# A change to a kernel

A Trainium2 kernel in Tile. Each change is traced through the code before it is run; then its result is given, and at the end why.

## The inputs

From the reference program:

~~~python
D_MODEL = 1024
BATCH = 1
SEQ = 128
DEPTH = 1
DEC_BATCH = 1
DEC_SEQ = 1024
PAST_LEN = 128
GRID_W = 64
MIX_WIDTH = D_MODEL
LRU_WIDTH = MIX_WIDTH // 2
LRU_BLOCKS = 8
LRU_BLOCK_W = LRU_WIDTH // LRU_BLOCKS
LRU_CONV_WIDTH = 4
LRU_CONV_PAD_LEFT = 2
LRU_C = 8.0
RET_WIDTH = MIX_WIDTH - LRU_WIDTH
RET_HEADS = 4
RET_HEAD_DIM = RET_WIDTH // RET_HEADS
RET_CHUNK = 128
IN_WIDTH = 2 * LRU_WIDTH + 4 * RET_WIDTH
FFN_HIDDEN = ((8 * D_MODEL // 3 + 127) // 128) * 128
FFN_CONV_WIDTH = 3
N_MOD = 6
EPS = 1e-6
kernel_name = 'hymba_rglru_retention_convffn_dit_step'
~~~

The reference program's inputs, by name, type and shape:

~~~text
x_prompt: float32 [1, 128, 1024]
x_sample: float32 [1, 1024, 1024]
state_lru_fw: float32 [1, 1, 512]
state_lru_bw: float32 [1, 1, 512]
state_ret_fw: float32 [1, 1, 4, 128, 128]
state_ret_bw: float32 [1, 1, 4, 128, 128]
c: float32 [1, 1024]
c_ctx: float32 [1024]
norm1_w: float32 [1, 1024]
w_mod: float32 [1, 1024, 6144]
b_mod: float32 [1, 6144]
w_in: float32 [1, 1024, 3072]
lru_conv_w: float32 [1, 4, 512]
lru_conv_b: float32 [1, 512]
lru_wa_fw: float32 [1, 8, 64, 64]
lru_ba_fw: float32 [1, 512]
lru_wx_fw: float32 [1, 8, 64, 64]
lru_bx_fw: float32 [1, 512]
lru_lambda_fw: float32 [1, 512]
lru_wa_bw: float32 [1, 8, 64, 64]
lru_ba_bw: float32 [1, 512]
lru_wx_bw: float32 [1, 8, 64, 64]
lru_bx_bw: float32 [1, 512]
lru_lambda_bw: float32 [1, 512]
ret_decay_fw: float32 [1, 4]
ret_decay_bw: float32 [1, 4]
ret_gn_w: float32 [1, 512]
w_out: float32 [1, 1024, 1024]
norm2_w: float32 [1, 1024]
ffn_w_gate: float32 [1, 1024, 2816]
ffn_w_up: float32 [1, 1024, 2816]
ffn_conv_w: float32 [1, 3, 3, 2816]
ffn_conv_b: float32 [1, 2816]
ffn_w_down: float32 [1, 2816, 1024]
final_norm_w: float32 [1024]
~~~

## The kernel

This version passes the check below. Parts that the changes do not touch are left out, as marked.

~~~python
import numpy as np
import concourse.bass as bass
import concourse.tile as tile
from concourse import mybir
F32 = mybir.dt.float32
F32R = mybir.dt.float32r
BF16 = mybir.dt.bfloat16
AF = mybir.ActivationFunctionType
ALU = mybir.AluOpType
MUL, ADD, SUB = ALU.mult, ALU.add, ALU.subtract
D = 1024
T = 1152
NB = 3
BW = 384
NT = 9
KD = 8
LW = 512
FH = 2816
NF = 22
EPS = 1e-6
U = T
HW = U + 16
EV, A0, AD, ND2 = 150, 4, 8, 4
P_N1, P_N2, P_CW, P_CB, P_GB, P_LAM, P_H0, P_GN = 0, 8, 16, 32, 36, 52, 385, 68
P_BM, P_FW, P_FB, P_NE, P_DL, P_C, P_BG = 72, 104, 302, 324, 352, 353, 369
NP = 393
SEQ = ('c1 m0 p0 x0 h0 m1 x1 h1 m2 x2 w1 c0 m3 x3 m4 x4 w2 m5 x5 l0 m6 x6 w3 p1 m7 x7 | '
       'y0 s0 t1 y1 s1 t2 l1 y2 s2 t3 y3 s3 t4 y4 s4 t5 y5 s5 t6 y6 s6 t7 y7 s7 t8 t0')
WARM, NU, CD = 4, 14, 1
PIN0 = True
PIN1 = False
PINH = True
PINS = False
G0 = 0
ND = (0, 6)
CPIN = ()
M0 = 9
FB = (6, 0, 1)
EXTRA = ((4, 'l', 0), (20, 'g', 0))
PA, PB = (), ()
PINL = True
PRE = (10, 300, 100)
PM = [(m, k) for m in (1, 2, 3) for k in range(0, 8, 2)]
TORD = (1, 2, 3, 0, 4, 5, 6, 7, 8)
ORDER = ("R0 L0 R0 L0 R0 L0 R0 R0 R1 L1 L0 R1 R0 L1 L1 R1 R1 R1 R1 L2 "
         "R2 L1 R2 L2 R2 R3 L2 R2 R2 R2 R3 L3 R3 R3 L3 R3 L3 R3 L2 L3")
FIRST = (0, 12, 16, 8)
class Rot:
    def __init__(self, views):
        self.v, self.i = views, -1
    def __call__(self):
        self.i += 1
        return self.v[self.i % len(self.v)]
def body(tc, I, O):
    nc = tc.nc
    V, S, G, PE, Q = nc.vector, nc.scalar, nc.gpsimd, nc.tensor, nc.sync
    from contextlib import ExitStack
    ctx = ExitStack()
    with ctx:
        cp_ = ctx.enter_context(tc.tile_pool(name="cst", bufs=1))
        wp = ctx.enter_context(tc.tile_pool(name="wp", bufs=1))
        hp = ctx.enter_context(tc.tile_pool(name="hp", bufs=16))
        pp = ctx.enter_context(tc.tile_pool(name="pp", bufs=1, space=bass.MemoryType.PSUM))
        dp = ctx.enter_context(tc.tile_pool(name="dp", bufs=1, space=bass.MemoryType.DRAM))
        ps = pp.tile([128, 8, 512], F32, name="ps")
        ysc = dp.tile([NT, KD, 128, 128], F32, name="ysc")
        x2sc = dp.tile([NT, 128, D], F32, name="x2sc")
        rvec = dp.tile([2, 4, 128], F32, name="rvec")
        tvec = dp.tile([4, 256], F32, name="tvec")
        mrow = dp.tile([2, 2, D], F32, name="mrow")
        hsc = dp.tile([6, 128, D], F32, name="hsc")
        asc = dp.tile([NF, 128, T], F32, name="asc")
        def new(n):
            uid[0] += 1
            return cp_.tile([128, n], F32, name="c%d" % uid[0])
        uid = [0]
        ident, par = new(128), new(NP)
        Ac2, Bc2 = new(16), new(16)
        stat, mh = new(32), new(8)
        nlru, b1c, gcol = new(8), new(16), new(16)
        def wr():
            return wp.tile([128, 1024], F32, name="wr", tag="wr", bufs=4)
        def wh():
            return wp.tile([128, 1024], F32R, name="wh", tag="wh", bufs=3)
        def wl():
            return wp.tile([128, 1024], F32R, name="wl", tag="wl", bufs=3)
        def wg():
            return wp.tile([128, 1024], F32, name="wg", tag="g", bufs=2)
        def wt():
            return wp.tile([128, 1024], F32, name="wt", tag="wt", bufs=2)
        def ht_(n=U, dt=F32R, name="h", h0=0):
            return hp.tile([128, HW], dt, name=name, tag="h")[:, h0:h0 + n]
        pj = tc.tile_pool(name="pj", bufs=1)
        pq = pj.__enter__()
        def u_(name, n=U, dt=F32):
            return pq.tile([128, n], dt, name=name, tag="u", bufs=NU)
        def t_(name, n, bufs):
            return pq.tile([128, n], F32, name=name, tag=name, bufs=bufs)
        Ac1, Bc1, rcol, ecol, negsp, halfsp, mc = (
            t_(n, w, 1) for n, w in (("Ac1", 16), ("Bc1", 16), ("rcol", 28), ("ecol", 28), ("negsp", 8), ("halfsp", 8), ("mc", 64)))
        def pc(o, n=1):
            return par[:, o:o + n]
        hh = [ht_(U + 2, name="hh", h0=HW - U - 2) for _ in range(KD)]
        hl = [ht_(U + 2, name="hl", h0=HW - U - 2) for _ in range(KD)]
        def b3(v):
            return v.rearrange("p (b n) -> p b n", b=NB)
        def psg(b0):
            return ps[:, b0:b0 + NB, 0:BW]
        gb = Rot([0, 3])
        sbk = Rot([6, 7])
        def mm(out, l, r, start, stop):
            PE.matmul(out, l, r, start=start, stop=stop, skip_group_check=True)
        after, last_load = None, [None]
        def prep(src, n=1024, new=None):
            with tc.high_priority(offset=PREP):
                raw, h, l = (a()[:, :n] for a in new or (wr, wh, wl))
                with tc.issue_after(after) if after else ExitStack():
                    last_load[0] = Q.dma_start(raw, src)
                S.activation(h, raw, AF.Copy)
                G.tensor_tensor(l, raw, h.bitcast(F32), SUB)
            return h, l
        def cols(b, shift):
            return slice(b * BW, (b + 1) * BW) if not shift else slice(0 if b == 0 else 2 + b * BW, 2 + (b + 1) * BW)
        def gemm_T(b0, w, xh, xl, shift=False):
            h, l = (a.rearrange("p (k m) -> p k m", m=128) for a in w)
            nk = len(xh)
            for k in range(nk):
                for i, (a, x) in enumerate(((h, xh), (h, xl), (l, xh))):
                    for b in range(NB):
                        o = slice(2 if shift and b else 0, BW + 2 if shift else BW)
                        mm(ps[:, b0 + b, o], a[:, k, :], x[k][:, cols(b, shift)],
                           k == 0 and i == 0, k == nk - 1 and i == 2)
        def mj():
            return pq.tile([128, D], BF16, name="mj")
        def order():
            return tc.issue_after(after) if after else ExitStack()
        def crow_load(c):
            with order():
                ld = Q.dma_start(crow[c], I["crow"][:, c * D:(c + 1) * D].to_broadcast([128, D]))
            S.activation(crow[c], crow[c], AF.Silu)
            return ld
        xs, xb, msc, msh = {}, {}, {}, {}
        def x_load(k):
            xs[k] = u_("xs")[:, BW:]
            with order():
                return Q.dma_start(xs[k], I["xt"][k, :, BW:])
        def y_load(k):
            xb[k] = t_(*YT[k])
            with order():
                return Q.dma_start(xb[k], I["xt"][k, :, :BW])
        def mod_load(k):
            msc[k] = wg() if k % 2 else wr()
            with order():
                return Q.dma_start(msc[k], I["wm"][0, k])
        def shift_load(k):
            msh[k] = wr()
            with order():
                return Q.dma_start(msh[k], I["wms"][k])
        def tok_load(t):
            raw = wg()
            with order():
                ld = Q.dma_start(raw, I["x"][t * 128:(t + 1) * 128])
            S.activation(raw, raw, AF.Square, accum_out=stat[:, t:t + 1])
            return ld
        def par_load(i):
            with order():
                return Q.dma_start(ident, I["ident"]) if i else Q.dma_start(par, I["par"])
        YT = [(n, BW, c) for n, c in (("kb", 2), ("qf", 1), ("qb", 1), ("am", 1), ("kb", 2), ("qf", 1), ("qb", 1), ("am", 1))]
# ... lines 169 to 178 left out
        PREP = 0
        wf, wf0, wx = [], [], []
        def wf_load(p, v=slice(0, D)):
            if v.start == 0:
                wf0.append(u_("wraw")[:, :D])
            with order():
                return Q.dma_start(wf0[p][:, v], I["wfirst"][p, :, v])
        def half_load(i):
            return wf_load(0, slice(i * 512, (i + 1) * 512))
        def wf_prep(k):
            p, v = k // 2, slice(k % 2 * 512, (k % 2 + 1) * 512)
            if k % 2 == 0:
                wf.append((wh(), wl()) if p < 3 else (u_("wf", D, F32R), u_("wf", D, F32R)))
            h, l = (a[:, v] for a in wf[p])
            S.activation(h, wf0[p][:, v], AF.Copy)
            tc.keep_in_program_order(V.tensor_tensor(l, wf0[p][:, v], h.bitcast(F32), SUB))
        def wl_load(i):
            raw = wr()
            wx.append(raw)
            with order():
                return Q.dma_start(raw, I["win"][EXTRA[i][0]])
        def wx_prep(i):
            h, l = u_("wf", D, F32R), u_("wf", D, F32R)
            wf.append((h, l))
            S.activation(h, wx[i], AF.Copy)
            tc.keep_in_program_order(V.tensor_tensor(l, wx[i], h.bitcast(F32), SUB))
        def loads(seq):
            nonlocal after
            for a in seq.split():
                ld = {"w": wf_load, "m": mod_load, "s": shift_load, "x": x_load, "y": y_load, "c": crow_load,
                      "p": par_load, "l": wl_load, "h": half_load, "t": tok_load}[a[0]](int(a[1])) or last_load[0]
                after = ld.ins
# ... lines 211 to 236 left out
        def cond(v, k):
            return v.rearrange("p (c k) -> p c k", c=2)[:, :, k]
# ... lines 239 to 252 left out
        SS = u_("ss")
        def scale(k, c, pin=False):
            mod_dot(Ac1, k, msc[k], crow, mj(), pin, cs=(c,), pool=(0,) if k in PA else ())
            a = Ac1[:, 8 * c + k:8 * c + k + 1]
            S.activation(a, a, AF.Identity, bias=nb[:, k:k + 1], scale=pc(P_N1 + k))
        def shift(k):
            mod_dot(Bc1, k, msh[k], crow, mj(), pool=(0,) if k in PB else ())
            sh, bm = cond(Bc1, k), pc(P_BM + 8 + k)
            S.activation(hh[k][:, 0:2], sh, AF.Identity, bias=bm)
            V.scalar_tensor_tensor(hl[k][:, 0:2], sh, bm, hh[k][:, 0:2].bitcast(F32), ADD, SUB)
        def modulate(k, c, src, lo, hi, pin=False):
            sc = Ac1[:, 8 * c + k:8 * c + k + 1]
            h = hh[k][:, 2 + lo:2 + hi]
            S.activation(h, src, AF.Copy, scale=sc)
            i = V.scalar_tensor_tensor(hl[k][:, 2 + lo:2 + hi], src, sc, h.bitcast(F32), MUL, SUB)
            if pin:
                tc.keep_in_program_order(i)
        def norm(blks, b):
            n = len(blks)
            t0, nt = 3 * blks[0], 3 * n
            ss, rs = stat[:, t0:t0 + nt], stat[:, 16 + t0:16 + t0 + nt]
            V.tensor_scalar(ss, ss, 1.0 / D, EPS, MUL, ADD)
            G.tensor_tensor(rs, ss, mh[:, 0:1].to_broadcast([128, nt]), ALU.pow)
            r = SS[:, t0 * 128:(t0 + nt) * 128]
            V.tensor_tensor(r.rearrange("p (t i) -> p t i", i=128), ident[:, None, :].to_broadcast([128, nt, 128]),
                            rs[:, :, None].to_broadcast([128, nt, 128]), MUL)
            for i, blk in enumerate(blks):
                mm(ps[:, b + i, 0:BW], ones, SS[:, blk * BW:(blk + 1) * BW], True, True)
            S.activation(r.rearrange("p (b n) -> p b n", b=n), ps[:, b:b + n, 0:BW], AF.Copy)
        def m_const(i, kind, c, src):
            d = mc[:, 2 * i:2 * i + 2]
            S.activation(d, src, AF.Copy, scale=128.0 ** -0.5 if kind == "k" else 1.0)
            if kind != "x":
                return [d]
            e = mc[:, 48 + 2 * c:50 + 2 * c]
            V.tensor_scalar(e, d, pc(P_CW + 8 + c), pc(P_CB + c), MUL, ADD)
            return [e, d]
        def m_func(kind, c):
            f = {"l": AF.Gelu_apprx_tanh, "g": AF.Silu}.get(kind, AF.Identity)
            sc = 128.0 ** -0.5 if kind == "k" else 1.0
            return ((f, pc(P_CW + 8 + c)), (f, 1.0)) if kind == "x" else ((f, sc),)
        def m_finish(kind, c, dst, cs, pin=False):
            for e, (d, (f, sc)) in enumerate(zip(dst, m_func(kind, c))):
                for n, v in enumerate((slice(0, 128), slice(128, T))):
                    i = S.activation(d[:, v], dst[-1][:, v], f, bias=cs[e][:, n:n + 1], scale=sc)
                    if pin:
                        tc.keep_in_program_order(i)
        def w_first(j, k):
            if j >= 4:
                return [v[:, k * 128:(k + 1) * 128] for v in wf[j]]
            return [v.rearrange("p (k j m) -> p k j m", k=2, j=4)[:, k % 2, j] for v in wf[k // 2]]
        def part(k, js, blks, bank, by_tile):
            prod = [(j, i, w, x) for j in js for i, (w, x) in enumerate(zip((0, 0, 1), (hh, hl, hh)))]
            prod = [p + (blk,) for p in (prod if by_tile else sorted(prod, key=lambda q: q[1])) for blk in blks]
            for j, i, w, x, blk in sorted(prod, key=lambda q: (q[1], q[4])) if k == 0 and len(blks) == 2 else prod:
                mm(ps[:, bank(j, blk), 2 if blk else 0:BW + 2], w_first(j, k)[w], x[k][:, cols(blk, True)],
                   k == 0 and i == 0, k == KD - 1 and i == 2)
        def sample(k):
            for lo, hi in ((BW, 2 * BW), (2 * BW, T)) if k == 0 else ((BW, T),):
                modulate(k, 1, xs[k][:, lo - BW:hi - BW], lo, hi, PINH)
        def block0(k):
            modulate(k, 0, xb[k][:, 0:128], 0, 128)
            modulate(k, 1, xb[k][:, 128:], 128, BW)
            shift(k)
# ... lines 317 to 334 left out
        FK = tuple(zip(FIRST, "xkvq", (0,) * 4)) + EXTRA
        def raw_out(i, b):
            S.activation(early[i][-1][:, BW:].rearrange("p (b n) -> p b n", b=2), ps[:, b:b + 2, 2:BW + 2], AF.Copy)
# ... lines 338 to 397 left out
        def mod_bg(m, k, dst, rows, junk, raw, pin=False):
            with tc.issue_after(after) if after and m < 4 else ExitStack():
                Q.dma_start(raw, I["wm"][m, k])
            mod_dot(dst, k, raw, rows, junk, pin, pool=(0,) if (m, k) in PM else ())
        def mod_gate(g, grow):
            for c in range(2):
                v = gcol[:, 8 * c:8 * c + 8]
                V.tensor_tensor(v, v, pc(P_BG + 8 * g, 8), ADD)
            b = 3 if g else sbk()
            PE.transpose(ps[0:16, b, 0:128], gcol, ident)
            S.activation(grow[0:16, 0:128], ps[0:16, b, 0:128], AF.Copy)
            Q.dma_start(mrow[g].rearrange("c (k n) -> (c k) n", n=128), grow[0:16, 0:128])
        todo = [(m, k) for m in (1, 2, 3) for k in range(KD)]
# ... lines 411 to 420 left out
        def lru(c):
# ... lines 422 to 432 left out
            gw = [a.rearrange("p (g m) -> p g m", m=128) for a in wgt]
            def gate(i, dst):
                g = gb()
                gemm_T(g, (gw[0][:, i, :], gw[1][:, i, :]), [xh], [xl])
                S.activation(b3(dst), psg(g), AF.Sigmoid, bias=pc(P_GB + 4 * i + c))
# ... lines 438 to 473 left out
        def ret(h):
            RK, = mtile(12 + h, "k", h)
            yield
            RV, = mtile(16 + h, "v", h)
            yield
            RVN, RSB, RSF = (u_(n) for n in ("rvn", "rsb", "rsf"))
# ... lines 480 to 488 left out
            SB, SF = (v[:, 0:1024].rearrange("p (c e) -> p c e", e=128) for v in (RSB, RSF))
# ... lines 490 to 529 left out
            RQ, = mtile(8 + h, "q", h)
            yield
            RG, = mtile(20 + h, "g", h)
            yield
            for blk in range(3):
# ... lines 535 to 560 left out
                var, rstd = gsc[:, 0:3], gsc[:, 3:6]
                V.tensor_scalar(var, ag[:, :, 1], EPS, None, ADD)
                G.tensor_tensor(rstd, var, mh[:, 0:3], ALU.pow)
                for i in range(3):
                    V.tensor_scalar(tl(on, i), ps[:, bo, i * 128:(i + 1) * 128], bnag[:, 2 * i:2 * i + 1],
                                    rstd[:, i:i + 1], SUB, MUL)
                b = sbk()
                for i in range(3):
                    PE.transpose(ps[:, b, i * 128:(i + 1) * 128], tl(on, i), ident)
                sl = slice(blk * BW, (blk + 1) * BW)
                V.scalar_tensor_tensor(RG[:, sl], ps[:, b, 0:BW], pc(P_GN + h), RG[:, sl], MUL, MUL)
                Q.dma_start(ysc[3 * blk:3 * blk + 3, 2 * h + 1].rearrange("t p i -> p t i"),
                            RG[:, sl].rearrange("p (t i) -> p t i", i=128))
            yield
        gens = {"LR"[i] + str(c): f(c) for c in range(4) for i, f in enumerate((lru, ret))}
        for i, g in enumerate(ORDER.split()):
            PREP = PRE[1] if i >= PRE[0] else PRE[2]
            next(gens[g])
            if i >= M0:
                mod_step()
        assert not todo
        Q.dma_start(O["nlru"], nlru)
        mod_gate(0, t_("so", 128, 1))
        g1 = [wg(), wg()]
        pj.__exit__(None, None, None)
        fpc = tc.tile_pool(name="fp", bufs=1)
        fp = fpc.__enter__()
        xb0 = [fp.tile([128, KD, BW], F32R, name="xb%d" % i) for i in range(2)]
        xq = {q: [fp.tile([128, 4, BW], F32R, name="x%s%d" % (q, i)) for i in range(2)] for q in ("11", "21", "22")}
        woh = [ht_(D, name="woh") for _ in range(KD)]
        wol = [ht_(D, name="wol") for _ in range(KD)]
        Y = {}
        def y_load(t, part):
            if part == 0:
                Y[t] = (wh(), wl())
            y, (h, l) = wr(), Y[t]
            sl = slice(0, 768) if part == 0 else slice(768, 1024)
            ks = slice(0, 6) if part == 0 else slice(6, 8)
            Q.dma_start(y[:, sl].rearrange("p (k i) -> p k i", i=128), ysc[t, ks].rearrange("k p i -> p k i"))
            S.activation(h[:, sl], y[:, sl], AF.Copy)
            V.tensor_tensor(l[:, sl], y[:, sl], h[:, sl].bitcast(F32), SUB)
        def wo_prep(k):
            raw = wr()
            Q.dma_start(raw, I["wout"][k])
            S.activation(woh[k], raw, AF.Copy)
            G.tensor_tensor(wol[k], raw, woh[k].bitcast(F32), SUB)
        def nat(pair, xh, xl, w_h, w_l, first, last, hs=(0, 1)):
            for h in hs:
                for i, (a, w) in enumerate(((xh, w_h), (xh, w_l), (xl, w_h))):
                    mm(ps[:, pair + h, :], a, w[:, h * 512:(h + 1) * 512], first and i == 0, last and i == 2)
        def y_mm(t, k, pair):
            h, l = Y[t]
            sl = slice(k * 128, (k + 1) * 128)
            nat(pair, h[:, sl], l[:, sl], woh[k], wol[k], k == 0, k == KD - 1)
        def x_row(t):
            xv = wr()
            Q.dma_start(xv, I["x"][t * 128:(t + 1) * 128])
            return xv
        def post(t, pair):
            xv = x_row(t)
            tm = wt()
            c = 0 if t == 0 else 1
            V.tensor_tensor(tm.rearrange("p (h n) -> p h n", h=2), ps[:, pair:pair + 2, :],
                            g1[c].rearrange("p (h n) -> p h n", h=2), MUL)
            V.tensor_tensor(xv, xv, tm, ADD)
            Q.dma_start(x2sc[t], xv)
            ss, rs = stat[:, t:t + 1], stat[:, 16 + t:17 + t]
            S.activation(tm, xv, AF.Square, accum_out=ss)
            V.tensor_scalar(ss, ss, 1.0 / D, EPS, MUL, ADD)
            G.tensor_tensor(rs, ss, mh[:, 0:1], ALU.pow)
            V.tensor_scalar(tm, xv, rs, None, MUL)
            ht = fp.tile([128, KD, 128], F32, name="ht", tag="ht")
            for q in range(2):
                b = sbk()
                for i in range(4):
                    k = 4 * q + i
                    PE.transpose(ps[:, b, i * 128:(i + 1) * 128], tm[:, k * 128:(k + 1) * 128], ident)
                for i in range(4):
                    k = 4 * q + i
                    S.activation(ht[:, k], ps[:, b, i * 128:(i + 1) * 128], AF.Identity,
                                 bias=Bc2[:, 8 * c + k:8 * c + k + 1], scale=Ac2[:, 8 * c + k:8 * c + k + 1])
            sl = slice(t % 3 * 128, (t % 3 + 1) * 128)
            parts = {0: ((xb0, ht),), 1: ((xq["11"], ht[:, 0:4]), (xq["21"], ht[:, 4:8])), 2: ((xq["22"], ht[:, 4:8]),)}
            for (xh, xl), src in parts[t // 3]:
                V.tensor_copy(xh[:, :, sl], src)
                V.tensor_tensor(xl[:, :, sl], src, xh[:, :, sl].bitcast(F32), SUB)
            if 3 <= t < 8:
                Q.dma_start(hsc[t - 3].rearrange("p (k i) -> p k i", i=128), ht)
            return ht
        pr = Rot([0, 2, 4, 0, 2, 4, 2, 4, 0])
        for c in range(2):
            Q.dma_start(g1[c], mrow[0, c:c + 1].to_broadcast([128, D]))
        pairs = {}
        for t in range(3):
            pairs[t] = pr()
            y_load(t, 0)
        for k in range(6):
            wo_prep(k)
            for t in range(3):
                y_mm(t, k, pairs[t])
        wo_prep(6)
        wo_prep(7)
        for t in range(3):
            y_load(t, 1)
            for k in (6, 7):
                y_mm(t, k, pairs[t])
            post(t, pairs[t])
        WO = (3, 6, 4, 7, 5, 8)
        y_load(WO[0], 0)
        for j, t in enumerate(WO[:-1]):
            p_ = pr()
            y_load(WO[j + 1], 0)
            y_load(t, 1)
            for k in range(KD):
                y_mm(t, k, p_)
            post(t, p_)
        p_ = pr()
        y_load(8, 1)
        gr, ga = [], [fp.tile([128, U], F32, name="ga")]
        pu, p1_ = fp.tile([128, 4 * BW], F32, name="pu"), Rot([0, 3])
        bw = lambda v, j: v[:, j * BW:(j + 1) * BW]
        X = {q: [[v[:, k] for k in range(4)] for v in xq[q]] for q in xq}
        X0 = [[v[:, k] for k in range(KD)] for v in xb0]
        psf = ps.rearrange("p b n -> p (b n)")
        cvp = psf[:, 0:U]
        reg = Rot([ps[:, b, 0:BW] for b in range(3, 8)])
        rs3 = lambda v: v[:, 128:].rearrange("p (r c) -> p r c", c=64)
        class Pinned:
            def __init__(self, e):
                self.e = e
            def __getattr__(self, op):
                f = getattr(self.e, op)
                return lambda *a, **k: tc.keep_in_program_order(f(*a, **k))
        v_, s_, g_, pe_ = (Pinned(e) for e in (V, S, G, PE))
        v3 = lambda v: v.rearrange("p (k m) -> p k m", m=128)
        def sw():
            return (wp.tile([128, 1024], F32R, name="sh", tag="g", bufs=2),
                    wp.tile([128, 1024], F32R, name="sl", tag="wt", bufs=2))
        class Mat:
            def __init__(self, p, m, raws=None):
                self.p, self.m, self.raw, self.w = p, m, [], {}
                for r in raws or (None, None):
                    self.load(r)
            def load(self, r=None):
                self.raw.append(wr() if r is None else r)
                Q.dma_start(self.raw[-1], I["wffn"][2 * self.p + len(self.raw) - 1, self.m])
            @property
            def d(self):
                return gr[2 * self.m:2 * self.m + 2]
            def split(self, name, raw):
# ... lines 711 to 714 left out
                for (o, i) in raw:
                    s_.activation(h[:, o], i, AF.Copy)
                for (o, i) in raw:
                    g_.tensor_tensor(l[:, o], i, h[:, o].bitcast(F32), SUB)
                f = [v3(v) for v in (h, l)]
                a, b = ([v[:, 4 * j:4 * j + 4] for v in f] for j in range(2))
                self.w.update({"n1": dict(n1=f, a11=a, a12=b), "n2": dict(n2=f, a22=b), "s12": dict(s1=a, s2=b),
                               "s43": dict(s4=a, s3=b)}[name])
            def n1(self):
                self.split("n1", [(slice(0, 1024), self.raw[0])])
            def n2(self):
                self.split("n2", [(slice(0, 1024), self.raw[1])])
            def sums(self, j):
                a11, a12, a21, a22 = (r[:, i * 512:(i + 1) * 512] for r in self.raw for i in range(2))
                if j == 0:
                    self.s = fp.tile([128, D], F32, name="s12", tag="ht")
                s1, s2 = self.s[:, :512], self.s[:, 512:]
                for o, x, y, op in (((s1, a21, a22, ADD), (s2, s1, a11, SUB)), ((a11, a11, a21, SUB), (a12, a12, s2, SUB)))[j]:
                    g_.tensor_tensor(o, x, y, op)
            def sums_in_place(self):
                a11, a12, a21, a22 = (r[:, i * 512:(i + 1) * 512] for r in self.raw for i in range(2))
                for o, x, y, op in ((a22, a21, a22, ADD), (a21, a11, a21, SUB), (a11, a22, a11, SUB), (a12, a12, a11, SUB)):
                    g_.tensor_tensor(o, x, y, op)
                self.s = None
            def s12(self):
                a, b = self.raw
                self.split("s12", [(slice(0, 1024), self.s)] if self.s is not None else
                           [(slice(0, 512), b[:, 512:]), (slice(512, 1024), a[:, :512])])
            def s43(self):
                a, b = self.raw
                self.split("s43", [(slice(0, 512), a[:, 512:]),
                                   (slice(512, 1024), a[:, :512] if self.s is not None else b[:, :512])])
            def prod(self, o, w, x, first):
                w = self.w[w]
                nk = len(x[0])
                for k in range(nk):
                    for i, (a, b) in enumerate(((0, 0), (0, 1), (1, 0))):
                        pe_.matmul(o, w[a][:, k, :], x[b][k], start=first and k == 0 and i == 0,
                                   stop=k == nk - 1 and i == 2, skip_group_check=True)
            def b0(self, j):
                o = reg()
                self.prod(o, "n%d" % (j + 1), X0, True)
                s_.activation(bw(self.d[j], 0), o, AF.Copy)
            def p1(self):
                self.A = reg()
                self.prod(self.A, "a11", X["11"], True)
                self.f = tmp(p1_())
                s_.activation(self.f, self.A, AF.Copy)
            def p2(self):
                self.prod(self.A, "a12", X["21"], False)
                s_.activation(bw(self.d[0], 1), self.A, AF.Copy)
            def p6(self):
                self.B = reg()
                self.prod(self.B, "s2", X["t2"], True)
                self.u = tmp(1)
                v_.tensor_tensor(self.u, self.f, self.B, ADD)
            def p5(self):
                self.C = reg()
                self.prod(self.C, "s1", X["t1"], True)
            def r5(self):
                self.v = tmp(2)
                v_.tensor_tensor(self.v, self.f, self.C, ADD)
            def p7(self):
                self.prod(self.B, "s3", X["t3"], False)
                v_.tensor_tensor(bw(self.d[1], 2), self.v, self.B, ADD)
            def p3(self):
                self.prod(self.C, "s4", X["22"], False)
                v_.tensor_tensor(bw(self.d[0], 2), self.u, self.C, ADD)
            def p4(self):
                self.prod(self.B, "a22", X["t4"], False)
                v_.tensor_tensor(bw(self.d[1], 1), self.f, self.B, ADD)
        def tmp(i):
            return bw(pu, i)
        class Conv:
            def __init__(self, n):
                self.n, self.g, self.u, self.o = n, gr[n % 2], gr[2 + n % 2], ga[n % 2]
                self.j = iter([(j, c) for j in range(9) if j != 4 for c in range(1 + (j // 3 == 1))])
            def center(self):
                n = self.n
                s_.activation(cvp, self.g, AF.Identity, bias=pc(P_FB + n), scale=pc(P_FW + 9 * n + 4))
            def taps(self, n):
                gs, cs, g = rs3(self.g), rs3(cvp), self.g
                for j, c in [next(self.j) for _ in range(n)]:
                    dr, dc = j // 3 - 1, j % 3 - 1
                    wt_ = pc(P_FW + 9 * self.n + j)
                    if c:
                        o = cvp[:, max(0, -dc):128 - max(0, dc)]
                        v_.scalar_tensor_tensor(o, g[:, max(0, dc):128 - max(0, -dc)], wt_, o, MUL, ADD)
                        continue
                    rl, rh, cl, ch = max(0, -dr), 16 - max(0, dr), max(0, -dc), 64 - max(0, dc)
                    o = cs[:, rl:rh, cl:ch]
                    v_.scalar_tensor_tensor(o, gs[:, rl + dr:rh + dr, cl + dc:ch + dc], wt_, o, MUL, ADD)
            def gelu(self):
                s_.activation(self.o, cvp, AF.Gelu_apprx_tanh)
            def gated(self):
                v_.tensor_tensor(self.o, self.o, self.u, MUL)
                Q.dma_start(asc[self.n], self.o)
        dw = []
        def w_down(e=g_):
            raw = wr()
            h, l = (wh(), wl()) if len(dw) % 5 < 3 else sw()
            Q.dma_start(raw, I["wdown"][len(dw) % NF])
            s_.activation(h, raw, AF.Copy)
            e.tensor_tensor(l, raw, h.bitcast(F32), SUB)
            dw.append((h, l))
        def a_prep(i):
            a = at()
            raw, h, l = (bw(a, j) for j in range(3))
            Q.dma_start(raw.bitcast(F32), asc[i % NF][:, i // NF * BW:(i // NF + 1) * BW])
            s_.activation(h, raw.bitcast(F32), AF.Copy)
            v_.tensor_tensor(l, raw.bitcast(F32), h.bitcast(F32), SUB)
            ah.append((h, l))
        ah = []
        class Down:
            n1 = n2 = staticmethod(w_down)
            def s43(self):
                for i in range(A0):
                    a_prep(i)
                w_down()
            def __getattr__(self, a):
                return lambda *x: None
        def matrix(M, nx, cA, cB, m):
            if m:
                cA.center()
            else:
                cA.gated()
                cB.taps(5)
            nx.n1()
            nx.sums(0)
            M.b0(0)
            if m:
                cA.taps(5)
            M.p1()
            if not m:
                cB.gelu()
            M.p6()
            if m:
                cA.taps(5)
            else:
                cB.gated()
            M.p5()
            M.r5()
            nx.s12()
            if m:
                cA.gelu()
            M.p2()
            if m:
                cB.center()
            nx.n2()
            nx.sums(1)
            M.p7()
            if m:
                cB.taps(4)
            M.b0(1)
            M.p3()
            if m:
                cB.taps(1)
            nx.s43()
            M.p4()
        Ma = Mat(0, 0)
        Ma.n1()
        Ma.n2()
        Mb = Mat(0, 1, [wr()])
        for k in range(KD):
            y_mm(8, k, p_)
        gr += [ht_(dt=F32, name="gr") for _ in range(3)]
        t123 = [[ht_(name="t") for _ in range(2)] for _ in range(4)]
        t4 = [ht_(name="t") for _ in range(3)]
        gr.insert(0, ht_(dt=F32, name="gr"))
        ga.append(ht_(dt=F32, name="ga"))
        def xt(T, hl):
            return [bw(t123[k][hl], T - 1) if T < 4 else bw(t4[hl], k) if k < 3 else bw(t4[2], hl) for k in range(4)]
        X.update({"t%d" % T: [xt(T, hl) for hl in range(2)] for T in range(1, 5)})
        def t_sum(i, a, b):
            a, b = (v.rearrange("p (k i) -> p k i", i=128) for v in (a, b))
            tt = [v[:, BW:].rearrange("p (k q i) -> p k q i", q=3, i=128) for v in gr[2:4]]
            r4 = gr[1][:, BW:BW + 512].rearrange("p (k i) -> p k i", i=128)
            for j, t in enumerate(tt):
                f, g = slice(2 * j, 2 * j + 2), slice(4 + 2 * j, 6 + 2 * j)
                V.tensor_tensor(t[:, :, 0], b[:, f], a[:, f], SUB)
                V.tensor_tensor(t[:, :, 1], b[:, g], t[:, :, 0], SUB)
                V.tensor_tensor(t[:, :, 2], b[:, g], b[:, f], SUB)
                V.tensor_tensor(r4[:, f], a[:, g], t[:, :, 1], SUB)
            return i, tt, r4
        def t_split(i, tt, r4):
            sl = slice(i * 128, (i + 1) * 128)
            for k in range(4):
                src = tt[k // 2][:, k % 2]
                h, l = (v.rearrange("p (q n) -> p q n", n=BW)[:, :, sl] for v in t123[k])
                S.activation(h, src, AF.Copy)
                V.tensor_tensor(l, src, h.bitcast(F32), SUB)
            for v, ks in ((t4[0:2], slice(0, 3)), ((t4[2], t4[2][:, BW:]), slice(3, 4))):
                h, l = (a[:, :(ks.stop - ks.start) * BW].rearrange("p (k n) -> p k n", n=BW)[:, :, sl] for a in v)
                S.activation(h, r4[:, ks], AF.Copy)
                V.tensor_tensor(l, r4[:, ks], h.bitcast(F32), SUB)
        def h_load(t, v):
            with tc.high_priority(offset=300):
                Q.dma_start(v, hsc[t - 3])
            return v
        Ma.b0(0)
        Ma.b0(1)
        t0 = t_sum(0, h_load(3, ga[0][:, :D]), h_load(6, pu[:, BW:BW + D]))
        Mb.n1()
        Mb.load(ga[0][:, :D])
        ht8 = post(8, p_).rearrange("p k i -> p (k i)")
        h4, h7, h5 = h_load(4, wg()), h_load(7, wg()), h_load(5, ga[1][:, :D])
        Ma.p1()
        Ma.p2()
        Ma.sums_in_place()
        Mb.n2()
        Mb.b0(0)
        Mb.b0(1)
        Mb.b0 = lambda j: None
        t_split(*t0)
        t_split(*t_sum(1, h4, h7))
        t_split(*t_sum(2, h5, ht8))
        Ma.s12()
        Ma.s43()
        Ma.p6()
        Ma.p5()
        Ma.r5()
        Ma.p7()
        Mb.sums(0)
        Mb.s12()
        Mb.sums(1)
        Ma.p3()
        Mb.s43()
        Ma.p4()
        at = Rot([v for k in t123 for v in k] + t4)
        for p in range(NF // 2):
            cA, cB = Conv(2 * p), Conv(2 * p + 1)
            Ma = Mat(p + 1, 0) if p + 1 < NF // 2 else Down()
            matrix(Mb, Ma, cA, cB, 1)
            if p + 1 < NF // 2:
                Mb = Mat(p + 1, 1)
                matrix(Ma, Mb, cA, cB, 0)
        fpc.__exit__(None, None, None)
        p2 = ctx.enter_context(tc.tile_pool(name="p2", bufs=1))
        n_ = lambda name, bufs=1, dt=F32: p2.tile([128, D], dt, name=name, tag=name, bufs=bufs)
        hv = lambda v: v.rearrange("p (h n) -> p h n", n=512)
        crow = g2 = fnw = None
        def out_tile(t, pair):
            halves = 2 if t == NT - 1 else 1
            ss, rs = stat[:, t:t + 1], stat[:, 16 + t:17 + t]
            part = stat[:, 30:32]
            xv = n_("xv", 3)
            Q.dma_start(xv, x2sc[t])
            dst = O["yp"] if t == 0 else O["ys"][(t - 1) * 128:t * 128]
            tm, sq = n_("tm", 3), n_("sq")
            w = D // halves
            for h in range(halves):
                sl = slice(h * w, (h + 1) * w)
                with tc.high_priority(offset=EV):
                    V.tensor_tensor(hv(tm[:, sl]), ps[:, pair + h * (halves - 1):pair + h + 3 - halves, :],
                                    hv(g2[0 if t == 0 else 1][:, sl]), MUL)
                    V.tensor_tensor(tm[:, sl], tm[:, sl], xv[:, sl], ADD)
                S.activation(sq[:, sl], tm[:, sl], AF.Square, scale=1.0 / 32,
                             accum_out=ss if halves == 1 else part[:, h:h + 1])
            if halves > 1:
                V.scalar_tensor_tensor(ss, part[:, 0:1], EPS, part[:, 1:2], ADD, ADD)
            else:
                V.tensor_scalar(ss, ss, EPS, None, ADD)
            G.tensor_tensor(rs, ss, mh[:, 0:1], ALU.pow)
            for h in range(halves):
                sl = slice(h * w, (h + 1) * w)
                V.scalar_tensor_tensor(tm[:, sl], tm[:, sl], rs, fnw[:, sl], MUL, MUL)
                Q.dma_start(dst[:, sl], tm[:, sl])
        mw = []
        for i in range(A0, AD):
            a_prep(i)
        w_down()
        cA.gated()
        cB.taps(5)
        pairs = ((6, 4, 0), (2, 6, 4), (0, 2, 6))
        def d_mm(g, n, i, hs=(0, 1)):
            h, l = (v[:, i * 128:(i + 1) * 128] for v in ah[g * NF + n])
            nat(pairs[g][i], h, l, *dw[g * NF + n], n == 0, n == NF - 1, hs)
        for g in range(3):
            for n in range(NF):
                j = g * NF + n
                if j + AD < 3 * NF:
                    a_prep(j + AD)
                if j not in (1, 2) and len(dw) < 3 * NF:
                    w_down(v_)
                for i in range(2 if j < 3 else 0 if j >= 3 * NF - ND2 else 3):
                    d_mm(g, n, i)
                if j == 3 * NF - 1:
                    for i, hs in ((0, (0, 1)), (1, (0, 1)), (2, (0,)), (2, (1,))):
                        for m in range(NF - ND2, NF):
                            d_mm(g, m, i, hs)
                        if hs[-1]:
                            out_tile(3 * g + i, pairs[g][i])
                if j == 2:
                    cB.gelu()
                    cB.gated()
                    for m in range(3):
                        d_mm(g, m, 2)
                        if m < 2:
                            w_down(v_)
                if j == 3:
                    crow = [n_("crow", 2) for c in range(2)]
                    for c in range(2):
                        crow_load(c)
                if 4 <= j < 12:
                    mw.append(n_("mw", 3))
                    Q.dma_start(mw[-1], I["wm"][4, j - 4])
                if 6 <= j < 14:
                    mod_dot(gcol, j - 6, mw[j - 6], crow, n_("mj2", 1, BF16), True)
                if j == 16:
                    mod_gate(1, n_("sq"))
                    g2 = [n_("g2", 2), n_("g2", 2)]
                    for c in range(2):
                        Q.dma_start(g2[c], mrow[1, c:c + 1].to_broadcast([128, D]))
                    fnw = n_("fnw")
                    Q.dma_start(fnw, I["fnw"].to_broadcast([128, D]))
            for i in range(3 if g < 2 else 0):
                out_tile(3 * g + i, pairs[g][i])
_OUTS = {"yp": (128, D), "ys": (1024, D), "nlru": (128, 8), "nret_fw": (4, 128, 128), "nret_bw": (4, 128, 128)}
def _pack(inputs):
    f = {k: np.asarray(v, dtype=np.asarray(v).dtype) for k, v in inputs.items()}
    col = lambda a, n: np.asarray(a).reshape(n, 128).T
    d = {}
    d["x"] = np.concatenate([f["x_prompt"][0], f["x_sample"][0]], 0)
    d["xt"] = d["x"].T.reshape(8, 128, T)
    par = np.zeros((128, NP), np.float32)
    def put(o, a):
        par[:, o:o + a.shape[1]] = a
# ... lines 1042 to 1044 left out
    put(P_CB, col(f["lru_conv_b"][0], 4))
    for i, n in enumerate(("lru_ba_fw", "lru_bx_fw", "lru_ba_bw", "lru_bx_bw")):
        put(P_GB + 4 * i, col(f[n][0], 4))
    for i, s in enumerate(("fw", "bw")):
        put(P_LAM + 4 * i, col(f["lru_lambda_" + s][0], 4))
        put(P_H0 + 4 * i, col(f["state_lru_" + s][0, 0], 4))
    put(P_LAM + 8, np.repeat(np.concatenate([f["ret_decay_fw"], f["ret_decay_bw"]], 1), 128, axis=0))
    put(P_GN, col(f["ret_gn_w"][0], 4))
    bm = f["b_mod"][0].reshape(6, D)
    for i, m in enumerate((1, 0, 3, 4)):
        put(P_BM + 8 * i, col(bm[m], 8))
    put(P_FW, f["ffn_conv_w"][0].reshape(9, NF, 128).transpose(2, 1, 0).reshape(128, 9 * NF))
    put(P_FB, col(f["ffn_conv_b"][0], NF))
    p = np.arange(128, dtype=np.float32)
    ne = np.stack([p + 1, 127 - p, 0 * p + 128, p + 1, 128 - p, p, 0 * p + 128], 1)
    put(P_NE, np.repeat(ne, 4, axis=1))
    par[127, P_DL] = 1.0
    for i, m in enumerate((2, 5)):
        put(P_BG + 8 * i, col(bm[m], 8))
    put(P_C, np.stack([col(f["c_ctx"], 8), col(f["c"][0], 8)], 2).reshape(128, 16))
    d["par"] = par
    d["ident"] = np.eye(128, dtype=np.float32)
    wm = f["w_mod"][0].reshape(D, 6, 8, 128).transpose(1, 2, 3, 0)
    d["wm"] = wm[[1, 3, 4, 2, 5]]
# ... lines 1069 to 1071 left out
    d["wfirst"] = d["win"][list(FIRST)].reshape(4, 128, 4, 2, 128).transpose(2, 1, 3, 0, 4).reshape(4, 128, 1024)
    wg = np.zeros((4, 128, 4, 128), np.float32)
    for i, n in enumerate(("lru_wa_fw", "lru_wx_fw", "lru_wa_bw", "lru_wx_bw")):
        for b in range(8):
            s = 64 * (b % 2)
            wg[b // 2, s:s + 64, i, s:s + 64] = f[n][0, b]
    d["wgate"] = wg.reshape(4, 128, 512)
    d["sret"] = np.stack([f["state_ret_fw"][0, 0], f["state_ret_bw"][0, 0]])
# ... lines 1080 to 1086 left out
def kernel(**inputs):
# ... lines 1088 to 1091 left out
    I = {n: nc.dram_tensor("in_" + n, a.shape, mybir.dt.from_np(a.dtype), kind="ExternalInput").ap()
         for n, a in arrays.items()}
    O = {n: nc.dram_tensor("out_" + n, s, F32, kind="ExternalOutput").ap() for n, s in _OUTS.items()}
# ... lines 1095 to 1102 left out
~~~

## The check

Each version is built for the chip and then run in the instruction-level simulator with its race detector on. The run must end, and the outputs must be finite and agree with the reference within bounds. A version can fail by a data race, a semaphore race, a deadlock, NaN or inf, wrong values, a read of memory that it has not written, or a refusal by the build. The simulator fills memory that was never written with NaN and refuses most reads of bytes that still belong to an earlier tile. Tile gives a tile its slot at its first write; tiles of one tag take their slots in the order in which the code first writes them, while other ready work may be reordered; a deadlock over slots is found when the kernel is built.

## Change 1, to the kernel above

~~~diff
--- before.py
+++ after.py
@@ -20,7 +20,7 @@
 EPS = 1e-6
 U = T
 HW = U + 16
-EV, A0, AD, ND2 = 150, 4, 8, 4
+EV, A0, AD, ND1, ND2, FK = 150, 3, 7, 4, 4, 6
 P_N1, P_N2, P_CW, P_CB, P_GB, P_LAM, P_H0, P_GN = 0, 8, 16, 32, 36, 52, 385, 68
 P_BM, P_FW, P_FB, P_NE, P_DL, P_C, P_BG = 72, 104, 302, 324, 352, 353, 369
 NP = 393
@@ -616,37 +616,58 @@
             xv = wr()
             Q.dma_start(xv, I["x"][t * 128:(t + 1) * 128])
             return xv
+        class Pinned:
+            def __init__(self, e):
+                self.e = e
+            def __getattr__(self, op):
+                f = getattr(self.e, op)
+                return lambda *a, **k: tc.keep_in_program_order(f(*a, **k))
+        v_, s_, g_, pe_ = (Pinned(e) for e in (V, S, G, PE))
+        class Post:
+            def __init__(self, t, pair, V=V, S=S, G=G, PE=PE):
+                self.__dict__.update(t=t, pair=pair, c=0 if t == 0 else 1, V=V, S=S, G=G, PE=PE)
+                self.xv = x_row(t)
+            def gate(self):
+                t, V, xv = self.t, self.V, self.xv
+                self.tm = tm = wt()
+                V.tensor_tensor(tm.rearrange("p (h n) -> p h n", h=2), ps[:, self.pair:self.pair + 2, :],
+                                g1[self.c].rearrange("p (h n) -> p h n", h=2), MUL)
+                V.tensor_tensor(xv, xv, tm, ADD)
+                Q.dma_start(x2sc[t], xv)
+            def norm(self):
+                t, tm, V = self.t, self.tm, self.V
+                ss, rs = stat[:, t:t + 1], stat[:, 16 + t:17 + t]
+                self.S.activation(tm, self.xv, AF.Square, accum_out=ss)
+                V.tensor_scalar(ss, ss, 1.0 / D, EPS, MUL, ADD)
+                self.G.tensor_tensor(rs, ss, mh[:, 0:1], ALU.pow)
+                V.tensor_scalar(tm, self.xv, rs, None, MUL)
+            def features(self):
+                t, c, tm = self.t, self.c, self.tm
+                ht = fp.tile([128, KD, 128], F32, name="ht", tag="ht")
+                for q in range(2):
+                    b = sbk()
+                    for i in range(4):
+                        k = 4 * q + i
+                        self.PE.transpose(ps[:, b, i * 128:(i + 1) * 128], tm[:, k * 128:(k + 1) * 128], ident)
+                    for i in range(4):
+                        k = 4 * q + i
+                        self.S.activation(ht[:, k], ps[:, b, i * 128:(i + 1) * 128], AF.Identity,
+                                          bias=Bc2[:, 8 * c + k:8 * c + k + 1], scale=Ac2[:, 8 * c + k:8 * c + k + 1])
+                if 3 <= t < 8:
+                    Q.dma_start(hsc[t - 3].rearrange("p (k i) -> p k i", i=128), ht)
+                return ht
+            def halves(self, ht):
+                t, V = self.t, self.V
+                sl = slice(t % 3 * 128, (t % 3 + 1) * 128)
+                parts = {0: ((xb0, ht),), 1: ((xq["11"], ht[:, 0:4]), (xq["21"], ht[:, 4:8])), 2: ((xq["22"], ht[:, 4:8]),)}
+                for (xh, xl), src in parts[t // 3]:
+                    V.tensor_copy(xh[:, :, sl], src)
+                    V.tensor_tensor(xl[:, :, sl], src, xh[:, :, sl].bitcast(F32), SUB)
         def post(t, pair):
-            xv = x_row(t)
-            tm = wt()
-            c = 0 if t == 0 else 1
-            V.tensor_tensor(tm.rearrange("p (h n) -> p h n", h=2), ps[:, pair:pair + 2, :],
-                            g1[c].rearrange("p (h n) -> p h n", h=2), MUL)
-            V.tensor_tensor(xv, xv, tm, ADD)
-            Q.dma_start(x2sc[t], xv)
-            ss, rs = stat[:, t:t + 1], stat[:, 16 + t:17 + t]
-            S.activation(tm, xv, AF.Square, accum_out=ss)
-            V.tensor_scalar(ss, ss, 1.0 / D, EPS, MUL, ADD)
-            G.tensor_tensor(rs, ss, mh[:, 0:1], ALU.pow)
-            V.tensor_scalar(tm, xv, rs, None, MUL)
-            ht = fp.tile([128, KD, 128], F32, name="ht", tag="ht")
-            for q in range(2):
-                b = sbk()
-                for i in range(4):
-                    k = 4 * q + i
-                    PE.transpose(ps[:, b, i * 128:(i + 1) * 128], tm[:, k * 128:(k + 1) * 128], ident)
-                for i in range(4):
-                    k = 4 * q + i
-                    S.activation(ht[:, k], ps[:, b, i * 128:(i + 1) * 128], AF.Identity,
-                                 bias=Bc2[:, 8 * c + k:8 * c + k + 1], scale=Ac2[:, 8 * c + k:8 * c + k + 1])
-            sl = slice(t % 3 * 128, (t % 3 + 1) * 128)
-            parts = {0: ((xb0, ht),), 1: ((xq["11"], ht[:, 0:4]), (xq["21"], ht[:, 4:8])), 2: ((xq["22"], ht[:, 4:8]),)}
-            for (xh, xl), src in parts[t // 3]:
-                V.tensor_copy(xh[:, :, sl], src)
-                V.tensor_tensor(xl[:, :, sl], src, xh[:, :, sl].bitcast(F32), SUB)
-            if 3 <= t < 8:
-                Q.dma_start(hsc[t - 3].rearrange("p (k i) -> p k i", i=128), ht)
-            return ht
+            p = Post(t, pair)
+            p.gate()
+            p.norm()
+            p.halves(p.features())
         pr = Rot([0, 2, 4, 0, 2, 4, 2, 4, 0])
         for c in range(2):
             Q.dma_start(g1[c], mrow[0, c:c + 1].to_broadcast([128, D]))
@@ -667,15 +688,13 @@
             post(t, pairs[t])
         WO = (3, 6, 4, 7, 5, 8)
         y_load(WO[0], 0)
-        for j, t in enumerate(WO[:-1]):
+        for j, t in enumerate(WO[:-2]):
             p_ = pr()
             y_load(WO[j + 1], 0)
             y_load(t, 1)
             for k in range(KD):
                 y_mm(t, k, p_)
             post(t, p_)
-        p_ = pr()
-        y_load(8, 1)
         gr, ga = [], [fp.tile([128, U], F32, name="ga")]
         pu, p1_ = fp.tile([128, 4 * BW], F32, name="pu"), Rot([0, 3])
         bw = lambda v, j: v[:, j * BW:(j + 1) * BW]
@@ -685,13 +704,6 @@
         cvp = psf[:, 0:U]
         reg = Rot([ps[:, b, 0:BW] for b in range(3, 8)])
         rs3 = lambda v: v[:, 128:].rearrange("p (r c) -> p r c", c=64)
-        class Pinned:
-            def __init__(self, e):
-                self.e = e
-            def __getattr__(self, op):
-                f = getattr(self.e, op)
-                return lambda *a, **k: tc.keep_in_program_order(f(*a, **k))
-        v_, s_, g_, pe_ = (Pinned(e) for e in (V, S, G, PE))
         v3 = lambda v: v.rearrange("p (k m) -> p k m", m=128)
         def sw():
             return (wp.tile([128, 1024], F32R, name="sh", tag="g", bufs=2),
@@ -871,12 +883,24 @@
                 cB.taps(1)
             nx.s43()
             M.p4()
+        p_ = [pr(), pr()]
+        y_load(8, 0)
+        y_load(5, 1)
+        y_load(8, 1)
+        P5 = Post(5, p_[0], v_, s_, g_, pe_)
         Ma = Mat(0, 0)
         Ma.n1()
+        for k in range(KD):
+            y_mm(5, k, p_[0])
+        P5.gate()
         Ma.n2()
+        P5.norm()
         Mb = Mat(0, 1, [wr()])
+        P8 = Post(8, p_[1], v_, s_, g_, pe_)
         for k in range(KD):
-            y_mm(8, k, p_)
+            if k == FK:
+                P5.halves(P5.features())
+            y_mm(8, k, p_[1])
         gr += [ht_(dt=F32, name="gr") for _ in range(3)]
         t123 = [[ht_(name="t") for _ in range(2)] for _ in range(4)]
         t4 = [ht_(name="t") for _ in range(3)]
@@ -891,44 +915,52 @@
             r4 = gr[1][:, BW:BW + 512].rearrange("p (k i) -> p k i", i=128)
             for j, t in enumerate(tt):
                 f, g = slice(2 * j, 2 * j + 2), slice(4 + 2 * j, 6 + 2 * j)
-                V.tensor_tensor(t[:, :, 0], b[:, f], a[:, f], SUB)
-                V.tensor_tensor(t[:, :, 1], b[:, g], t[:, :, 0], SUB)
-                V.tensor_tensor(t[:, :, 2], b[:, g], b[:, f], SUB)
-                V.tensor_tensor(r4[:, f], a[:, g], t[:, :, 1], SUB)
-            return i, tt, r4
-        def t_split(i, tt, r4):
+                v_.tensor_tensor(t[:, :, 0], b[:, f], a[:, f], SUB)
+                v_.tensor_tensor(t[:, :, 1], b[:, g], t[:, :, 0], SUB)
+                v_.tensor_tensor(t[:, :, 2], b[:, g], b[:, f], SUB)
+                v_.tensor_tensor(r4[:, f], a[:, g], t[:, :, 1], SUB)
             sl = slice(i * 128, (i + 1) * 128)
-            for k in range(4):
-                src = tt[k // 2][:, k % 2]
-                h, l = (v.rearrange("p (q n) -> p q n", n=BW)[:, :, sl] for v in t123[k])
-                S.activation(h, src, AF.Copy)
-                V.tensor_tensor(l, src, h.bitcast(F32), SUB)
-            for v, ks in ((t4[0:2], slice(0, 3)), ((t4[2], t4[2][:, BW:]), slice(3, 4))):
-                h, l = (a[:, :(ks.stop - ks.start) * BW].rearrange("p (k n) -> p k n", n=BW)[:, :, sl] for a in v)
-                S.activation(h, r4[:, ks], AF.Copy)
-                V.tensor_tensor(l, r4[:, ks], h.bitcast(F32), SUB)
+            n_ = lambda v: v.rearrange("p (q n) -> p q n", n=BW)[:, :, sl]
+            return ([(tt[k // 2][:, k % 2], *(n_(v) for v in t123[k])) for k in range(4)],
+                    [(r4[:, :3], *(n_(v[:, :3 * BW]) for v in t4[:2])),
+                     (r4[:, 3:], *(n_(v[:, :BW]) for v in (t4[2], t4[2][:, BW:])))])
+        def t_split(sums, part, *todo):
+            for src, h, l in sums[part]:
+                if "h" in todo:
+                    s_.activation(h, src, AF.Copy)
+                if "l" in todo:
+                    v_.tensor_tensor(l, src, h.bitcast(F32), SUB)
         def h_load(t, v):
             with tc.high_priority(offset=300):
                 Q.dma_start(v, hsc[t - 3])
             return v
+        both = (0, 1)
+        t0 = t_sum(0, h_load(3, ga[0][:, :D]), h_load(6, pu[:, BW:BW + D]))
+        Mb.load(ga[0][:, :D])
+        h4, h5, h7 = h_load(4, wg()), h_load(5, ga[1][:, :D]), h_load(7, pu[:, BW:BW + D])
+        P8.gate()
+        t_split(t0, 0, "h", "l")
+        P8.norm()
+        Ma.sums_in_place()
+        t_split(t0, 1, "h", "l")
         Ma.b0(0)
         Ma.b0(1)
-        t0 = t_sum(0, h_load(3, ga[0][:, :D]), h_load(6, pu[:, BW:BW + D]))
+        t1 = t_sum(1, h4, h7)
+        Ma.p1()
+        ht8 = P8.features()
         Mb.n1()
-        Mb.load(ga[0][:, :D])
-        ht8 = post(8, p_).rearrange("p k i -> p (k i)")
-        h4, h7, h5 = h_load(4, wg()), h_load(7, wg()), h_load(5, ga[1][:, :D])
-        Ma.p1()
+        Ma.s12()
+        for p in both:
+            t_split(t1, p, "h", "l")
         Ma.p2()
-        Ma.sums_in_place()
+        Mb.b0(0)
         Mb.n2()
-        Mb.b0(0)
+        t2 = t_sum(2, h5, ht8.rearrange("p k i -> p (k i)"))
+        t_split(t2, 0, "h", "l")
         Mb.b0(1)
         Mb.b0 = lambda j: None
-        t_split(*t0)
-        t_split(*t_sum(1, h4, h7))
-        t_split(*t_sum(2, h5, ht8))
-        Ma.s12()
+        t_split(t2, 1, "h", "l")
+        P8.halves(ht8)
         Ma.s43()
         Ma.p6()
         Ma.p5()
@@ -980,11 +1012,12 @@
                 V.scalar_tensor_tensor(tm[:, sl], tm[:, sl], rs, fnw[:, sl], MUL, MUL)
                 Q.dma_start(dst[:, sl], tm[:, sl])
         mw = []
+        cB.taps(3)
         for i in range(A0, AD):
             a_prep(i)
+        cB.taps(2)
         w_down()
         cA.gated()
-        cB.taps(5)
         pairs = ((6, 4, 0), (2, 6, 4), (0, 2, 6))
         def d_mm(g, n, i, hs=(0, 1)):
             h, l = (v[:, i * 128:(i + 1) * 128] for v in ah[g * NF + n])
@@ -994,9 +1027,9 @@
                 j = g * NF + n
                 if j + AD < 3 * NF:
                     a_prep(j + AD)
-                if j not in (1, 2) and len(dw) < 3 * NF:
+                if not 0 < j < ND1 and len(dw) < 3 * NF:
                     w_down(v_)
-                for i in range(2 if j < 3 else 0 if j >= 3 * NF - ND2 else 3):
+                for i in range(2 if j < ND1 else 0 if j >= 3 * NF - ND2 else 3):
                     d_mm(g, n, i)
                 if j == 3 * NF - 1:
                     for i, hs in ((0, (0, 1)), (1, (0, 1)), (2, (0,)), (2, (1,))):
@@ -1004,14 +1037,14 @@
                             d_mm(g, m, i, hs)
                         if hs[-1]:
                             out_tile(3 * g + i, pairs[g][i])
-                if j == 2:
+                if j == ND1 - 1:
                     cB.gelu()
                     cB.gated()
-                    for m in range(3):
+                    for m in range(ND1):
                         d_mm(g, m, 2)
-                        if m < 2:
+                        if m < ND1 - 1:
                             w_down(v_)
-                if j == 3:
+                if j == ND1:
                     crow = [n_("crow", 2) for c in range(2)]
                     for c in range(2):
                         crow_load(c)
~~~

### Trace

1. The hunks in order.
   - Constants: A0 4→3, AD 8→7, new module names ND1 = 4 and FK = 6.
   - `Pinned` moves up, and `post` becomes class `Post` with `gate`, `norm`, `features`, `halves` (tags wr, wt, ht; banks of `pair`, 6 and 7; xb0/xq; hsc).
   - The WO loop stops after tile 7, and tile 5 leaves it.
   - New opening: `p_ = [pr(), pr()]`, loads of Y[8] and the tail of Y[5], then P5 and P8 interleaved with Ma/Mb.
   - `t_sum` is pinned on the vector engine and returns lists; `t_split` takes a part. h7 moves from tag g to `pu`.
   - Down phase: taps 5 become 3 + 2, and the first `ND1` steps skip output 2.

2. PSUM pairs. `pr` is `Rot([0, 2, 4, 0, 2, 4, 2, 4, 0])`. Tiles 0–2 take 0, 2, 4; tiles 3, 6, 4, 7 take 0, 2, 4, 2. Then `p_ = [4, 0]`, so tile 5 is in banks 4–5 and tile 8 in 0–1. Transposes use 6–7. Tile 7's banks 2–3 are read by its own `post` before `reg`'s first use of bank 3 in program order, and Tile orders same-bank accesses of two engines. This closes.

3. wr slots (4). `y_load(8, 0)`, `y_load(5, 1)`, `y_load(8, 1)` and P5.xv take the four. Mat(0,0) takes the first two again, whose readers are the splits just before. Mb's raw takes the third, and P8.xv takes P5.xv's slot after `P5.norm`, which precedes it in the code. The later wr tile, in Mat(1, 0), follows `P8.norm`. No cycle appears in the printed lines.

4. Tag g. g1 holds both slots. `h4 = wg()` is now the only new g tile at that point; it takes the slot of g1[0], last read in `post(0, ...)`. g1[1] is last read by `P8.gate()`. How `split` picks its tiles is left out, so nothing more is claimed about that ring.

5. `pu` reuse. h6 and then h7 both go to `pu[:, BW:BW + D]`. The second load must follow `t_sum(0, ...)`, which reads h6; it is traced after it and Tile tracks that write-after-read, the high priority notwithstanding. `Ma.p1` writes columns 0–383 of `pu`, clear of h7, and `tmp(1)` and `tmp(2)` are written only after t1 was formed.

6. The r4 area `gr[1][:, BW:BW + 512]` and the tt areas in gr[2], gr[3] are rewritten by t1. Both parts of t0 are split before `t1 = t_sum(1, h4, h7)`. `b0` of Ma and Mb writes only columns 0–383 of gr. This closes.

7. Who writes tile 5's features? The old `post(5, p_)` wrote `hsc[2]` and columns 256–383 of xq["11"] and xq["21"] (5 // 3 = 1, 5 % 3 = 2). Now the only call is

   `if k == FK:` / `P5.halves(P5.features())`

   inside `for k in range(KD)`. With FK = 6 it would run at the seventh trip. Which FK does this line see?

8. The body of the kernel holds, at the level of `def raw_out`, the line `FK = tuple(zip(FIRST, "xkvq", (0,) * 4)) + EXTRA`. That indentation is inside `with ctx:` of `body`, so FK is a local of `body`, and the module's `FK = ..., 6` is not seen there. The diff does not touch this line. The local FK is a tuple of six triples: (0,'x',0), (12,'k',0), (16,'v',0), (8,'q',0), (4,'l',0), (20,'g',0).

9. Loop by hand: k = 0: `0 == (...)` is False; k = 6: `6 == (...)` is False, as an int never equals a tuple; k = 7: False. The call never happens and Python raises nothing. Nothing else calls `P5.features` or `P5.halves`; `P5.gate` and `P5.norm` do run, so x2sc[5] is written.

10. What reads the missing bytes? `h5 = h_load(5, ga[1][:, :D])` copies `hsc[2]`, DRAM that only `features` with t = 5 would write. hsc[0], [1], [3] and [4] come from tiles 3, 4, 6, 7. So this DMA reads unwritten bytes (NaN) for ga[1], which `t2 = t_sum(2, h5, ...)` is to use.

11. The SBUF read: `Ma.p1` runs `self.prod(self.A, "a11", X["11"], True)`, whose moving operand is all 384 columns of each k of xq["11"]. Columns 0–127 and 128–255 are written by tiles 3 and 4; 256–383 by no one. Is that space fresh or old? pj was closed just before fp opened. pj's tag u alone is 14 × 1152 × 4 = 64,512 bytes per partition. In fp, xb0 takes 2 × 8 × 384 × 4 = 24,576 bytes and the six xq tiles 6 × 6,144 = 36,864, together 61,440. If fp starts where pj started, the gap lies on pj's former tiles. The simulator refuses most reads of bytes that still belong to an earlier tile, this matmul's among them; if instead the bytes are fresh, the read is of never-written memory.

12. Down phase, briefly. `at` has 8 + 3 = 11 tiles; at j = 3 `a_prep(10)` fills the eleventh while ah[0..3] wait for output 2, and `a_prep(11)` comes after the m loop. dw has 4 entries before j = 0 and 5 after it, enough for d_mm up to j = 3 (index 3) and at j = 4 (index 4). The three calls inside the m loop reuse sets after `d_mm(g, m, 2)`. Taps 3 + 2 total the old 5, with cvp in banks 0–2 while outputs 0 and 1 use 6–7 and 4–5. This closes.

13. Weighing. The gap of steps 7–11 is certain on every schedule: the feature code for tile 5 is dead, because a local tuple shadows the constant. Its first effects are a DMA from unwritten DRAM and a matmul over SBUF columns never written under their tile's name. The DMA may merely carry NaN, so NaN is the rival label. The matmul's read of leftover pj bytes is what the simulator refuses, so the forecast is a read of unwritten or stale memory.

Verdict before the run: it reads memory that it has not written, or goes out of bounds (chance of passing: 2 in 100).

### Result

The version produced NaN or inf.

~~~text
NonfiniteError: hsc_75 has 131072 nan elements, 100%
~~~

## Trying a fix

Steps 8 to 10 found this: the tuple `FK` of `body` hides the constant 6. The 131072 elements of `hsc_75`, 128 × 1024, all NaN, are the unwritten `hsc[2]` that `h5` loads. The repair must give the trip number a name that `body` does not rebind.

~~~diff
--- before.py
+++ after.py
@@ -21,5 +21,5 @@
 U = T
 HW = U + 16
-EV, A0, AD, ND1, ND2, FK = 150, 3, 7, 4, 4, 6
+EV, A0, AD, ND1, ND2, P5K = 150, 3, 7, 4, 4, 6
 P_N1, P_N2, P_CW, P_CB, P_GB, P_LAM, P_H0, P_GN = 0, 8, 16, 32, 36, 52, 385, 68
 P_BM, P_FW, P_FB, P_NE, P_DL, P_C, P_BG = 72, 104, 302, 324, 352, 353, 369
@@ -899,5 +899,5 @@
         P8 = Post(8, p_[1], v_, s_, g_, pe_)
         for k in range(KD):
-            if k == FK:
+            if k == P5K:
                 P5.halves(P5.features())
             y_mm(8, k, p_[1])
~~~

The seventh trip now runs `P5.features` and `P5.halves`, which write `hsc[2]` and the last 128 columns of each row in `xq["11"]` and `xq["21"]` before their readers. The new work uses banks 6 and 7, beside tile 8 in banks 0 and 1, and its `ht` tile ends its use before `P8.features`. A slot cycle among the pinned instructions, resting on the left-out start of `split`, is the remaining risk; the printed rings show none. Chance of passing: 88 in 100.

The patched version passed the check.

The pass confirms that tile 5's features reach their readers once the call runs; the patched version was not run on a chip. The patch cures the fault and gives up nothing: the interleaving at the seventh trip is what the change wanted. The forecast's slot risk rested on the left-out start of `split`, and no cycle showed. Renaming the local tuple instead would touch its uses, some perhaps left out.

## Why change 1 failed

The rule is Python scoping, read from the code: a name assigned anywhere in a function, and not declared `global` or `nonlocal` there, is local to all of it, and a use in that function, or in one nested in it, finds that local before the module's name. An int compared with a tuple is False and raises nothing, so the call is lost silently.

In the kernel before the change, `post(t, p_)` ran for tile 5 unconditionally, and the local `FK` met no module constant of that name.

A chip would be harmed too: by the code, tile 5's features would be missing from `hsc[2]` and from columns 256 to 383 of `xq["11"]` and `xq["21"]`, so stale bytes would enter the products.

The trace in hindsight. The cause was found, but the predicted outcome was wrong: a refused read was forecast, and NaN came. Steps 7 to 10 decided it.

False is step 13's ranking, "The matmul's read of leftover pj bytes is what the simulator refuses, so the forecast is" that read. The run stopped on NaN in `hsc`; `h_load(5, ...)` stands before `Ma.p1()` in the code and is raised in priority. Step 13 had itself set NaN down as the rival.

Whether the columns of step 11 would be refused was not run; its placement of fp over pj was a guess. Step 4 leaned on the left-out `split`. The patched version's pass supports the closures of steps 2 to 6 and 12 in the simulator only.

To carry over. When a change adds a module-level constant, search the function that uses it, and the functions around that one, for a local assignment of the same name; where unwritten DRAM is loaded as float before unwritten SBUF is read, expect the NaN of the load first.
